# A change to a kernel

A Trainium2 kernel in Tile for eight cores. Each change is traced through the code before it is run; then its result is given, and at the end why.

## The inputs

From the reference program:

~~~python
D_MODEL = 1024
BATCH = 1
SEQ = 512
DEPTH = 1
CTX_LEN = 256
GRID_W = 64
CONV_DIM = D_MODEL
CONV_K = 31
SSM_EXPAND = 2
SSM_INNER = SSM_EXPAND * D_MODEL
SSM_HEAD_DIM = 64
SSM_HEADS = SSM_INNER // SSM_HEAD_DIM
SSM_GROUPS = 8
SSM_HPG = SSM_HEADS // SSM_GROUPS
SSM_STATE = 128
SSM_CONV_K = 5
SSM_CHUNK = 128
SSM_GN = SSM_GROUPS * SSM_STATE
XBC_DIM = SSM_INNER + 2 * SSM_GN
D_FF = 4 * D_MODEL
N_BRANCH = 2
COL_XBC = 0
COL_DT = COL_XBC + XBC_DIM
COL_Z = COL_DT + 2 * SSM_HEADS
COL_GLU = COL_Z + SSM_INNER
COL_GATE = COL_GLU + 2 * CONV_DIM
PROJ_DIM = COL_GATE + N_BRANCH * D_MODEL
EPS = 1e-6
kernel_name = "hybrid_conformer_ssd_prefix_dit_block"
F32 = jnp.float32
_first_inputs = setup_float32
_narrow_inputs = setup_float32
~~~

The reference program's inputs, by name, type and shape, before any split over the cores:

~~~text
x: bfloat16 [1, 512, 1024]
c: bfloat16 [1, 1024]
ctx: bfloat16 [1, 256, 1024]
c_ctx: bfloat16 [1024]
w_ada: bfloat16 [1, 1024, 6144]
b_ada: bfloat16 [1, 6144]
norm1_w: bfloat16 [1, 1024]
norm2_w: bfloat16 [1, 1024]
w_in: bfloat16 [1, 1024, 10304]
conv_dw_w: bfloat16 [1, 31, 1024]
conv_dw_b: bfloat16 [1, 1024]
conv_ln_w: bfloat16 [1, 1024]
conv_ln_b: bfloat16 [1, 1024]
w_conv_out: bfloat16 [1, 1024, 1024]
b_conv_out: bfloat16 [1, 1024]
ssm_conv_w: bfloat16 [1, 5, 4096]
ssm_conv_b: bfloat16 [1, 4096]
ssm_dt_bias: bfloat16 [1, 2, 32]
ssm_a_log: bfloat16 [1, 2, 32]
ssm_d: bfloat16 [1, 32]
ssm_norm_w: bfloat16 [1, 2048]
w_ssm_out: bfloat16 [1, 2048, 1024]
w_o: bfloat16 [1, 1024, 1024]
w_mlp1: bfloat16 [1, 1024, 4096]
w_mlp2: bfloat16 [1, 4096, 1024]
final_norm_w: bfloat16 [1024]
~~~

## The kernel

This version passes the check below. Parts that the changes do not touch are left out, as marked.

~~~python
from concourse import mybir, bass
AF = mybir.ActivationFunctionType
ALU = mybir.AluOpType
BF = mybir.dt.bfloat16
F32 = mybir.dt.float32
AX8 = ("core_a", "core_b", "hbm")
GRP = [list(range(8))]
EPS = 1e-6
RSQ = AF.Abs_reciprocal_sqrt
NPE = 9
DG31 = [(0, 3), (3, 2), (5, 4)]
SPL = [0, 640, 608, 544, 640, 640]
NEG = -1.0e30
COL_DT, COL_Z, COL_GLU, COL_GATE = 4096, 4160, 6208, 8256
def input_shard_spec():
    return {
        "w_conv_out": (None, None, AX8),
        "w_ssm_out": (None, None, AX8),
        "w_o": (None, None, AX8),
        "w_mlp1": (None, None, AX8),
        "w_mlp2": (None, AX8, None),
        "conv_dw_w": (None, None, AX8),
# ... lines 23 to 31 left out
def kernel(tc, ins, outs):
    ET = mybir.EngineType
    with tc.manual_schedule(engines={ET.PE, ET.Activation, ET.DVE, ET.SP}):
        body(tc, ins, outs)
def body(tc, ins, outs):
    nc = tc.nc
    V, S, G, T, Q = nc.vector, nc.scalar, nc.gpsimd, nc.tensor, nc.sync
    out = outs[0]
    nstream = [0]
    def coll(dst, src, dst_sync=None, **pat):
        nstream[0] += 1
        red = "reduce" in pat
        dsync = dst if dst_sync is None else dst_sync
        with tc.collective(replica_groups=GRP, shared_outs=[dsync], shared_ins=[src] if red else [],
                           sems=1, stream="s%d" % nstream[0]) as cc:
            (recv,) = cc.sems
            n = cc.remote_dma_broadcast_einops(dst, src, remote_sem=recv, **pat)
            cc.wait_inc(recv, n, acquire=[dsync], acquire_for_writing=[src] if red else [])
    with tc.sbuf_pool(name="sb", bufs=1) as sb, tc.psum_pool(name="ps", bufs=8) as pp:
        share = {"xpad": "g2b", "xn0": "uT", "xn1": "t1", "xn2": "uT", "xn3": "t1", "XR": "xsb", "XL": "wGb", "XC": "wGa", "acc": "wada1", "yall0": "xsb", "yall1": "wbig", "x1a0": "hT", "x1a1": "wxs", "oall0": "dg31", "oall1": "xp",
                 "mall0": "wada2", "sacc": "yz", "saccb": "un", "saccg": "offs", "mall1": "wada1", "part0": "wz", "part1": "xw", "fin0": "Lsum", "fin1": "Mt", "fin2": "wada2", "fin3": "wada1", "oall2": "xsb", "oall3": "wbig", "hid0": "dg5", "hid1": "wB"}
        def st(shape, dt, name):
            return sb.tile(shape, dt, name=name, tag=share.get(name, name))
        def pst():
            return pp.tile([128, 512], F32, name="ps", tag="ps")
        def pst_bf():
            return pp.tile([128, 1024], BF, name="psb", tag="ps")
# ... lines 59 to 68 left out
        S.activation(out=tbl[:, 3:4], in_=epst[0:1, :], func=AF.Tanh)
# ... lines 70 to 83 left out
        def win(tile, off, n):
            Q.dma_start(out=tile[:], in_=ins["w_in"][0, :, bass.ds(pid * n + off, n)].rearrange("(k p) c -> p k c", p=128))
# ... lines 86 to 106 left out
        def warm(n):
            pw = pst()
            for i in range(n):
                T.matmul(pw[:], lhsT=zz[:, 0:128], rhs=zz[:], start=True, stop=True)
        warm(6)
        pA = pst_bf()
        T.transpose(pA[:, 0:16], vecA[:], ident[0:16, 0:16])
        vA = st([128, 26], F32, "vA")
        V.tensor_copy(out=vA[:, 0:16], in_=pA[:, 0:16])
        csil = st([128, 8, 2], BF, "csil")
        tc2 = st([128, 16], F32, "tc2")
        S.activation(out=tc2[:], in_=vA[:, 0:16], func=AF.Tanh, scale=0.5)
        S.activation(out=tbl[:, 0:1], in_=epst[0:1, :], func=RSQ)
        V.scalar_tensor_tensor(out=csil[:].rearrange("p k n -> p n k"), in0=tc2[:].rearrange("p (n k) -> p n k", n=2), scalar=1.0, in1=vA[:, 0:16].rearrange("p (n k) -> p n k", n=2), op0=ALU.add, op1=ALU.mult)
        warm(6)
        ssx = st([128, 2, 6], F32, "ssx")
        rx = st([128, 6], F32, "rx")
        junk = st([128, 768], BF, "junk")
        junk2 = st([128, 512], BF, "junk2")
        hT = st([128, 8, 768], BF, "hT")
        def sq_tile(t):
            n = SPL[t]
            if n == 0:
                V.scalar_tensor_tensor(out=hT[:, 0:2, 0:512], in0=xsb[:, t, :].rearrange("p (a b) -> p a b", a=2), scalar=1.0 / 1024, in1=xsb[:, t, :].rearrange("p (a b) -> p a b", a=2), op0=ALU.mult, op1=ALU.mult, accum_out=ssx[:, 1, t:t + 1])
                S.activation(out=rx[:, t:t + 1], in_=ssx[:, 1, t:t + 1], func=RSQ, bias=epst[:])
                return
            S.activation(out=junk[:, 0:n], in_=xsb[:, t, 0:n], func=AF.Square, scale=1.0 / 32, accum_out=ssx[:, 0, t:t + 1])
            V.scalar_tensor_tensor(out=junk2[:, 0:1024 - n], in0=xsb[:, t, n:1024], scalar=1.0 / 1024, in1=xsb[:, t, n:1024], op0=ALU.mult, op1=ALU.mult, accum_out=ssx[:, 1, t:t + 1])
        def rx_tiles(a, b):
            V.scalar_tensor_tensor(out=rx[:, a:b], in0=ssx[:, 0, a:b], scalar=EPS, in1=ssx[:, 1, a:b], op0=ALU.add, op1=ALU.add)
            S.activation(out=rx[:, a:b], in_=rx[:, a:b], func=RSQ)
        def diag_tile(t):
            V.tensor_scalar(out=xsb[:, t, :], in0=xsb[:, t, :], scalar1=rx[:, t:t + 1], scalar2=None, op0=ALU.mult)
        s1 = st([128, 8, 2], F32, "s1")
        def hT_mm(ps, tiles, j0):
            for j, t in enumerate(tiles):
                for kt in range(8):
                    T.transpose(ps[kt][:, (j0 + j) * 128:(j0 + j + 1) * 128], xsb[:, t, kt * 128:(kt + 1) * 128], ident[:])
        def hT_evac(ps, lo, w, n):
            for kt in range(8):
                p = ps[kt]
                if kt in (0, 2, 4, 5, 7):
                    V.tensor_scalar(out=hT[:, kt, lo:lo + w], in0=p[:, 0:w], scalar1=s1[:, kt, n:n + 1], scalar2=modA[:, kt, n:n + 1], op0=ALU.mult, op1=ALU.add)
                else:
                    S.activation(out=hT[:, kt, lo:lo + w], in_=p[:, 0:w], func=AF.Identity, scale=s1[:, kt, n:n + 1], bias=modA[:, kt, n:n + 1])
        sq_tile(0)
        sq_tile(1)
        diag_tile(0)
        T.transpose(pA[:, 16:18], vecA2[:], ident[0:2, 0:2])
        V.tensor_copy(out=vA[:, 16:18], in_=pA[:, 16:18])
# ... lines 157 to 164 left out
        V.scalar_tensor_tensor(out=modo[:], in0=pm[:, 0:4].rearrange("p (b n) -> p b n", b=2), scalar=0.5, in1=vA[:, 16:18].unsqueeze(2).to_broadcast([128, 2, 2]), op0=ALU.mult, op1=ALU.add)
        modA = st([128, 16, 2], F32, "modA")
        T.transpose(pA[:, 18:26], vecA3[:], ident[0:8, 0:8])
        V.tensor_copy(out=vA[:, 18:26], in_=pA[:, 18:26])
        coll(modA[:].rearrange("p (r b) n -> p r (b n)", r=8), modo[:].rearrange("p b n -> p (b n)"), repeat="R p f -> S p R f")
        wGa = st([128, 8, 128], BF, "wGa")
        wB = st([128, 8, 128], BF, "wB")
# ... lines 172 to 206 left out
        Q.dma_start(out=w2[:], in_=ins["w_mlp2"][0].rearrange("(k p) c -> p k c", p=128))
        wso = st([128, 16, 128], BF, "wso")
        Q.dma_start(out=wso[:], in_=ins["w_ssm_out"][0].rearrange("(k p) c -> p k c", p=128))
        w1 = st([128, 8, 512], BF, "w1")
        Q.dma_start(out=w1[:], in_=ins["w_mlp1"][0].rearrange("(k p) c -> p k c", p=128))
# ... lines 212 to 225 left out
        V.scalar_tensor_tensor(out=s1[:], in0=modA[:, 8:16, :], scalar=1.0, in1=vA[:, 18:26].unsqueeze(2).to_broadcast([128, 8, 2]), op0=ALU.add, op1=ALU.mult)
        ps = [pst_bf() for kt in range(8)]
        def keep(n):
            for i in range(n):
                T.transpose(ps[7][:, 512:640], zz[:, 0:128], ident[:])
# ... lines 231 to 236 left out
        S.activation(out=tbl[:, 1:2], in_=epst[0:1, :], func=AF.Tanh)
# ... lines 238 to 268 left out
        def inproj(i, ctx):
            p = pst()
            n, lo, dst = (256, 512, 518) if ctx else (512, 0, 2)
            for kt in range(8):
                T.matmul(p[:, 0:n], lhsT=wt[i](kt), rhs=hT[:, kt, lo:lo + n], start=(kt == 0), stop=(kt == 7))
            if True:
                S.activation(out=xp[:, i, dst:dst + n], in_=p[:, 0:n], func=AF.Copy)
            else:
                V.tensor_copy(out=xp[:, i, dst:dst + n], in_=p[:, 0:n])
        def hT_ctx(kts):
            for kt in kts:
                p = pst_bf()
                for j in range(2):
                    T.transpose(p[:, j * 128:(j + 1) * 128], xsb[:, 4 + j, kt * 128:(kt + 1) * 128], ident[:])
                if kt in (1, 3, 5, 7):
                    V.tensor_scalar(out=hT[:, kt, 512:768], in0=p[:, 0:256], scalar1=s1[:, kt, 1:2], scalar2=modA[:, kt, 1:2], op0=ALU.mult, op1=ALU.add)
                else:
                    S.activation(out=hT[:, kt, 512:768], in_=p[:, 0:256], func=AF.Identity, scale=s1[:, kt, 1:2], bias=modA[:, kt, 1:2])
# ... lines 287 to 292 left out
        V.tensor_copy(out=vC[:], in_=pC[:, 0:32])
        vCh = st([128, 31], F32, "vCh")
        V.tensor_scalar(out=vCh[:], in0=vC[:, 0:31], scalar1=0.5, scalar2=None, op0=ALU.mult)
        vCb = st([128, 31], BF, "vCb")
        V.tensor_copy(out=vCb[:], in_=vCh[:])
        dg31 = st([128, NPE, 128], BF, "dg31")
        def build31(lo, n):
            G.tensor_tensor(out=dg31[:, lo:lo + n, :], in0=ident[:].unsqueeze(1).to_broadcast([128, n, 128]), in1=vCb[:, lo:lo + n].unsqueeze(2).to_broadcast([128, n, 128]), op=ALU.mult)
        for lo, n in DG31[:2]:
            build31(lo, n)
        cB = st([128, 2, 4, 128], BF, "cB")
        V.tensor_copy(out=cB[0:64], in_=sel[0:64].unsqueeze(1).unsqueeze(3).to_broadcast([64, 2, 4, 128]))
        V.tensor_copy(out=cB[64:128], in_=mB[64:128].unsqueeze(2).to_broadcast([64, 2, 4, 128]))
        XL = st([128, 4, 2, 128], BF, "XL")
        V.tensor_copy(out=XL[:].rearrange("p c d q -> p c (d q)"), in_=mA[:].rearrange("p d q -> p (d q)").unsqueeze(1).to_broadcast([128, 4, 256]))
        tg = st([128, 512], BF, "tg")
        S.activation(out=tg[:], in_=pb[:], func=AF.Tanh, scale=0.5)
        for t in (4, 5):
            sq_tile(t)
        V.scalar_tensor_tensor(out=rx[:, 4:6], in0=ssx[:, 0, 4:6], scalar=EPS, in1=ssx[:, 1, 4:6], op0=ALU.add, op1=ALU.add)
# ... lines 313 to 317 left out
        V.scalar_tensor_tensor(out=up[:, :, 15:79], in0=tg[:].rearrange("p (s t) -> p s t", s=8), scalar=1.0, in1=pa[:].rearrange("p (s t) -> p s t", s=8), op0=ALU.add, op1=ALU.mult)
        for t in (4, 5):
            diag_tile(t)
        inproj(2, False)
        pB = pst_bf()
        T.transpose(pB[:, 0:20], vecB[0:20, :], ident[0:20, 0:20])
        vB = st([128, 48], F32, "vB")
        vBb = st([128, 20], BF, "vBb")
        V.tensor_copy(out=vBb[:], in_=pB[:, 0:20])
        dg5 = st([128, 20, 128], BF, "dg5")
        for lo in (10, 15, 0, 5):
            G.tensor_tensor(out=dg5[:, lo:lo + 5, :], in0=ident[:].unsqueeze(1).to_broadcast([128, 5, 128]), in1=vBb[:, lo:lo + 5].unsqueeze(2).to_broadcast([128, 5, 128]), op=ALU.mult)
        id16 = st([128, 16], BF, "id16")
        selS = st([128, 4, 16, 4], BF, "selS")
# ... lines 332 to 339 left out
        acc = st([128, 2, 512], F32, "acc")
        def taps(lo, hi):
            for j in range(lo, hi):
                a = acc[:, (j - NPE) % 2].rearrange("p (s t) -> p s t", s=8)
                if j == NPE:
                    V.tensor_scalar(out=a, in0=up[:, :, j:j + 64], scalar1=vCh[:, j:j + 1], scalar2=vC[:, 31:32], op0=ALU.mult, op1=ALU.add)
                elif j == NPE + 1:
                    V.tensor_scalar(out=a, in0=up[:, :, j:j + 64], scalar1=vCh[:, j:j + 1], scalar2=None, op0=ALU.mult)
                else:
                    V.scalar_tensor_tensor(out=a, in0=up[:, :, j:j + 64], scalar=vCh[:, j:j + 1], in1=a, op0=ALU.mult, op1=ALU.add)
        S.activation(out=tbl[:, 2:3], in_=epst[0:1, :], func=AF.Softplus)
        taps(NPE, NPE + 2)
        inproj(0, False)
        hT_ctx(range(8))
        XR = st([128, 4, 2, 4, 128], BF, "XR")
        for c in range(4):
            (S.copy if c < 1 else G.tensor_copy)(out=XR[:, c].rearrange("p d h q -> p (d h q)"), in_=cB[:].rearrange("p d h q -> p (d h q)"))
        inproj(1, False)
        taps(NPE + 2, NPE + 6)
        pdt = pst()
# ... lines 360 to 363 left out
        V.tensor_tensor(out=dtb[:], in0=pdt[:, 0:48].rearrange("p (t i) -> p t i", t=6), in1=smallb[:, 1, :].unsqueeze(1).to_broadcast([128, 6, 8]), op=ALU.add)
        dt = st([128, 6, 8], F32, "dt")
        S.activation(out=dt[:], in_=dtb[:], func=AF.Softplus)
        dtc = st([128, 4, 8], F32, "dtc")
        dta = st([128, 6, 8], F32, "dta")
        V.scalar_tensor_tensor(out=dta[:], in0=dt[:], scalar=-1.0, in1=aexp[:].unsqueeze(1).to_broadcast([128, 6, 8]), op0=ALU.mult, op1=ALU.mult)
        V.tensor_scalar(out=dtc[:], in0=dt[:, 0:4, :], scalar1=1e-30, scalar2=None, op0=ALU.max)
        lnd = st([128, 4, 8], F32, "lnd")
        S.activation(out=lnd[:], in_=dtc[:], func=AF.Ln)
        inproj(3, False)
        pB = pst_bf()
        T.transpose(pB[:, 0:48], vecB[0:48, :], ident[0:48, 0:48])
        inproj(2, True)
        taps(NPE + 6, NPE + 10)
        V.tensor_copy(out=vB[:], in_=pB[:, 0:48])
        pc = pst()
        cum6 = pc[:, 0:48].rearrange("p (t i) -> p t i", i=8)
        tot6 = pc[:, 48:96].rearrange("p (t i) -> p t i", i=8)
        T.matmul(cum6[:, :, 0:4], lhsT=tri[:, 0, :], rhs=dta[:, :, 0:4], start=True, stop=True)
        T.matmul(cum6[:, :, 4:8], lhsT=tri[:, 1, :], rhs=dta[:, :, 4:8], start=True, stop=True)
        T.matmul(tot6, lhsT=tri[:, 2, :], rhs=dta[:], start=True, stop=True)
        E = st([128, 112], F32, "E")
        cums = st([128, 12, 8], F32, "cums")
        V.tensor_copy(out=cums[:].rearrange("p t i -> p (t i)"), in_=pc[:, 0:96])
        ex = st([128, 6, 8], F32, "ex")
        V.tensor_tensor(out=ex[:], in0=cums[:, 6:12], in1=cums[:, 0:6], op=ALU.subtract)
        V.tensor_tensor(out=ex[:, 4, 0:4], in0=ex[:, 4, 0:4], in1=cums[:, 11, 0:4], op=ALU.add)
        V.tensor_tensor(out=ex[:, 5, 4:8], in0=ex[:, 5, 4:8], in1=cums[:, 10, 4:8], op=ALU.add)
        S.activation(out=E[:, 0:64].rearrange("p (u t i) -> p u t i", u=2, i=8), in_=pc[:, 0:96].rearrange("p (u t i) -> p u t i", u=2, i=8)[:, :, 0:4], func=AF.Exp)
        S.activation(out=E[:, 64:112], in_=ex[:].rearrange("p t i -> p (t i)"), func=AF.Exp)
# ... lines 394 to 396 left out
        V.tensor_copy(out=cv5[:, 0], in_=cum4)
        V.tensor_tensor(out=cv5[:, 1], in0=lnd[:].rearrange("p t (d h) -> p t d h", d=2), in1=cum4, op=ALU.subtract)
        r1 = st([128, 8, 2, 4], F32, "r1")
        V.tensor_copy(out=parts[:, :, :, 0:4], in_=cv[:])
        V.tensor_tensor(out=r1[:], in0=cv[:], in1=parts[:, :, :, 0:4], op=ALU.subtract)
        V.tensor_copy(out=parts[:, :, :, 4:8], in_=r1[:])
        V.tensor_tensor(out=parts[:, :, :, 8:12], in0=r1[:], in1=parts[:, :, :, 4:8], op=ALU.subtract)
        wgt = st([128, 6, 8], BF, "wgt")
        V.tensor_tensor(out=wgt[:], in0=E[:, 64:112].rearrange("p (t i) -> p t i", i=8), in1=dt[:], op=ALU.mult)
        inproj(0, True)
        inproj(1, True)
        pT = [pst_bf(), pst_bf()]
        for cd in range(8):
            T.transpose(pT[cd // 4][0:64, (cd % 4) * 128:(cd % 4 + 1) * 128], parts[:, cd].rearrange("p y a -> p (y a)"), ident[:])
        XC = st([32, 8, 128], BF, "XC")
# ... lines 412 to 415 left out
        for c in range(4):
            for d in range(2):
                (G if c > 1 and d == 1 else V).tensor_tensor(out=XR[0:32, c, d], in0=XC[:, 2 * c + d, :].unsqueeze(1).to_broadcast([32, 4, 128]), in1=cB[0:32, d], op=ALU.mult)
        taps(NPE + 10, NPE + 14)
        Lsum = st([128, 4, 4, 128], BF, "Lsum")
        def segs(c):
            Lt = []
            for d in range(2):
                pS = pst()
                T.matmul(pS[:], lhsT=XL[:, c, d, :], rhs=XR[:, c, d].rearrange("p h q -> p (h q)"), start=True, stop=True)
                L = sb.tile([128, 4, 128], BF, name="L", tag="L%d" % d, bufs=2)
                S.activation(out=L[:].rearrange("p h q -> p (h q)"), in_=pS[:], func=AF.Exp)
                Lt.append(L)
            G.tensor_tensor(out=Lsum[:, c], in0=Lt[0][:], in1=Lt[1][:], op=ALU.add)
# ... lines 430 to 441 left out
        V.tensor_tensor(out=acc[:, 0], in0=pu[:], in1=acc[:, 0], op=ALU.add)
        V.tensor_tensor(out=uc[:], in0=acc[:, 0], in1=acc[:, 1], op=ALU.add)
# ... lines 444 to 452 left out
        BT = st([128, 768], BF, "BT")
        CT = st([128, 512], BF, "CT")
# ... lines 455 to 457 left out
        S.activation(out=BT[:, 0:512], in_=p[:], func=AF.Silu, bias=vB[:, 20:21])
# ... lines 459 to 461 left out
        S.activation(out=BT[:, 512:768], in_=p[:, 0:256], func=AF.Silu, bias=vB[:, 20:21])
# ... lines 463 to 465 left out
        S.activation(out=CT[:], in_=p[:], func=AF.Silu, bias=vB[:, 21:22])
        xtok = st([128, 6, 256], BF, "xtok")
        def xsconv(pr):
            p = pst()
            T.matmul(p[:].rearrange("p (t c) -> p t c", t=2), lhsT=ones[0:1, :], rhs=xsb_row[:].unsqueeze(1).to_broadcast([1, 2, 256]), start=True, stop=False)
            for tt in range(2):
                t = pr * 2 + tt
                off = t * 128 if t < 4 else 516 + (t - 4) * 128
                for i in range(2):
                    o = p[:, tt * 256 + i * 128:tt * 256 + (i + 1) * 128]
                    for j in range(5):
                        T.matmul(o, lhsT=xp[:, i, off + j:off + j + 128], rhs=dg5[:, 5 * i + j, :], start=False, stop=(tt == 1 and i == 1 and j == 4))
            S.activation(out=xtok[:, pr * 2:pr * 2 + 2, :].rearrange("p t c -> p (t c)"), in_=p[:], func=AF.Silu)
        gts = [st([128, 512], BF, "g%d" % i) for i in range(2)]
        pgs = {}
        def gate_mm(k, lo, n, a, b):
            if a == 0:
                pgs[k, lo] = pst()
            for kt in range(a, b):
                T.matmul(pgs[k, lo][:, 0:n], lhsT=(wgs, wgc)[k][:, kt, :], rhs=hT[:, kt, lo:lo + n], start=(kt == 0), stop=(kt == 7))
        def gate(k, lo, n, a=0):
            if a or (k, lo) not in pgs:
                gate_mm(k, lo, n, a, 8)
            p = pgs[k, lo]
            g = gts[k][:, lo:lo + n]
            S.activation(out=g, in_=p[:, 0:n], func=AF.Tanh, scale=0.5)
            V.tensor_scalar(out=g, in0=g, scalar1=0.5, scalar2=0.5, op0=ALU.mult, op1=ALU.add)
# ... lines 493 to 495 left out
        def xweight(eng, t, d):
            eng.tensor_tensor(out=xw[:, t, d], in0=xtok[:, t, :].rearrange("p (h e) -> p h e", h=4),
                              in1=wgt[:, t, 4 * d:4 * d + 4].unsqueeze(2).to_broadcast([128, 4, 64]), op=ALU.mult)
# ... lines 499 to 505 left out
        for t in range(4):
            T.matmul(pcb[:, t * 128:(t + 1) * 128], lhsT=BT[:, t * 128:(t + 1) * 128], rhs=CT[:, t * 128:(t + 1) * 128], start=True, stop=True)
        cbT = st([128, 4, 128], BF, "cbT")
        S.activation(out=cbT[:].rearrange("p t q -> p (t q)"), in_=pcb[:], func=AF.Copy)
        Btok = st([128, 6, 128], BF, "Btok")
        pt = pst_bf()
        for t in range(6):
            T.transpose(pt[:, t * 128:(t + 1) * 128], BT[:, t * 128:(t + 1) * 128], ident[:])
        S.activation(out=Btok[:].rearrange("p t n -> p (t n)"), in_=pt[:, 0:768], func=AF.Copy)
        pt = pst_bf()
        for t in range(4):
            T.transpose(pt[:, t * 128:(t + 1) * 128], uc[:, t * 128:(t + 1) * 128], ident[:])
        ucv = st([128, 4, 128], BF, "ucv")
        S.activation(out=ucv[:].rearrange("p t c -> p (t c)"), in_=pt[:, 0:512], func=AF.Copy)
        Mt = st([128, 4, 4, 128], BF, "Mt")
        def decay_cb(t):
            V.tensor_tensor(out=Mt[:, t], in0=Lsum[:, t], in1=cbT[:, t, :].unsqueeze(1).to_broadcast([128, 4, 128]), op=ALU.mult)
# ... lines 523 to 527 left out
        bsta = st([128, 8, 24], F32, "bsta")
        coll(bsta[:], bst[:].rearrange("p t k -> p (t k)"), repeat="R p f -> S p R f")
        E2 = st([128, 3, 2, 4], F32, "E2")
        for i in range(3):
# ... lines 532 to 536 left out
        for t in (4, 5):
            T.matmul(pX[:], lhsT=Btok[:, t, :], rhs=xw[:, t].rearrange("p d h e -> p (d h e)"), start=(t == 4), stop=(t == 5))
        S.activation(out=Hst[:, 0].rearrange("p d c -> p (d c)"), in_=pX[:], func=AF.Copy)
        xweight(G, 1, 1)
        zs = st([128, 4, 256], BF, "zs")
        zp = {}
        def z_mm(t):
            if t % 2 == 0:
                zp[t // 2] = pst()
            tt = t % 2
            for kt in range(8):
                T.matmul(zp[t // 2][:, tt * 256:(tt + 1) * 256], lhsT=hT[:, kt, t * 128:(t + 1) * 128], rhs=wz[:, kt, :], start=(kt == 0), stop=(kt == 7))
        def z_act(pr):
            p = zp[pr]
            S.activation(out=zs[:, pr * 2:pr * 2 + 2, :].rearrange("p t c -> p (t c)"), in_=p[:], func=AF.Silu)
        pst_s = {}
        def state_mm(i):
            p = pst()
            pst_s[i] = p
            for d, t in ((0, i), (1, 3 - i)):
                T.matmul(p[:, d * 256:(d + 1) * 256], lhsT=Btok[:, t, :], rhs=xw[:, t, d].rearrange("p h e -> p (h e)"), start=True, stop=True)
        tmps = {}
        def state_mul(i):
            tmps[i] = sb.tile([128, 512], F32, name="stp", tag="stp", bufs=1)
            src = pX[:].rearrange("p (i e) -> p i e", i=8) if i == 0 else Hst[:, i].rearrange("p d (h e) -> p (d h) e", h=4)
            V.tensor_tensor(out=tmps[i][:].rearrange("p (i e) -> p i e", i=8), in0=src,
                            in1=E2[:, i].rearrange("p d h -> p (d h)").unsqueeze(2).to_broadcast([128, 8, 64]), op=ALU.mult)
        def state_add(i):
            V.tensor_tensor(out=Hst[:, i + 1].rearrange("p d c -> p (d c)"), in0=tmps[i][:], in1=pst_s[i][:], op=ALU.add)
        decay_cb(2)
        xweight(V, 3, 1)
        xweight(G, 2, 1)
        state_mul(0)
        z_mm(0)
        state_mm(0)
        z_mm(1)
        z_act(0)
        state_add(0)
        xweight(V, 2, 0)
        state_mm(1)
        state_mm(2)
        mv = st([128, 4, 2], F32, "mv")
        bview = bsta[:].rearrange("p r (t k) -> p t r k", t=4)
        for t in range(4):
            V.bn_aggr(out=mv[:, t, :], in_=bview[:, t])
        V.tensor_scalar(out=mv[:, :, 1], in0=mv[:, :, 1], scalar1=EPS, scalar2=None, op0=ALU.add)
        G.tensor_tensor(out=mv[:, :, 1], in0=mv[:, :, 1], in1=mhalf[:], op=ALU.pow)
        state_mul(1)
        decay_cb(3)
        state_add(1)
        nmr = st([128, 4], F32, "nmr")
        V.scalar_tensor_tensor(out=nmr[:], in0=mv[:, :, 0], scalar=-1.0, in1=mv[:, :, 1], op0=ALU.mult, op1=ALU.mult)
        un = st([128, 4, 128], BF, "un")
        for t in range(2):
            S.activation(out=un[:, t, :], in_=ucv[:, t, :], func=AF.Identity, scale=mv[:, t, 1:2], bias=nmr[:, t:t + 1])
        state_mul(2)
        vBn = st([128, 16], BF, "vBn")
        V.tensor_copy(out=vBn[:], in_=vB[:, 32:48])
        for k in range(4):
            G.tensor_tensor(out=wso[:, 4 * k:4 * k + 4, :], in0=wso[:, 4 * k:4 * k + 4, :], in1=vBn[:, 4 * k:4 * k + 4].unsqueeze(2).to_broadcast([128, 4, 128]), op=ALU.mult)
        state_add(2)
        z_mm(2)
        z_mm(3)
        ssy = st([128, 4], F32, "ssy")
        yT = [st([128, 516], BF, "yT%d" % i) for i in range(2)]
        yall = [st([128, 8, 516], BF, "yall%d" % i) for i in range(2)]
        offs = st([128, 4, 8, 64], BF, "offs")
        yz = st([128, 4, 256], BF, "yz")
        po, py = {}, {}
        def y_off(t):
            po[t] = pst()
            for d, i in ((0, t), (1, 3 - t)):
                T.matmul(po[t][:, d * 256:(d + 1) * 256], lhsT=CT[:, t * 128:(t + 1) * 128], rhs=Hst[:, i, d, :], start=True, stop=True)
            if t == 1:
                for i in range(8):
                    S.activation(out=offs[:, t, i, :], in_=po[t][:, i * 64:(i + 1) * 64], func=AF.Copy, scale=E[:, t * 8 + i:t * 8 + i + 1])
                return
            V.tensor_tensor(out=offs[:, t], in0=po[t][:].rearrange("p (i e) -> p i e", i=8), in1=E[:, t * 8:(t + 1) * 8].unsqueeze(2).to_broadcast([128, 8, 64]), op=ALU.mult)
        def y_diag(t):
            py[t] = pst()
            for h in range(4):
                o = py[t][:, h * 64:(h + 1) * 64]
                T.matmul(o, lhsT=dgD[:, h, :], rhs=xtok[:, t, h * 64:(h + 1) * 64], start=(h == 0), stop=False)
                T.matmul(o, lhsT=Mt[:, t, h, :], rhs=xtok[:, t, h * 64:(h + 1) * 64], start=False, stop=False)
        def y_sum(t):
            for d in range(2):
                T.matmul(py[t][:, 0:256], lhsT=ident[:], rhs=offs[:, t, 4 * d:4 * d + 4, :].rearrange("p h e -> p (h e)"), start=False, stop=(d == 1))
            V.tensor_tensor(out=yz[:, t, :], in0=py[t][:, 0:256], in1=zs[:, t, :], op=ALU.mult)
        def y_sq(t):
            S.activation(out=junk[:, 0:256], in_=yz[:, t, :], func=AF.Square, accum_out=ssy[:, t:t + 1])
        def y_out(t):
            pt = pst_bf()
            for i in range(2):
                T.transpose(pt[:, i * 128:(i + 1) * 128], yz[:, t, i * 128:(i + 1) * 128], ident[:])
            hf, lo = t // 2, (t % 2) * 128
            S.activation(out=yT[hf][:, 0:512].rearrange("p (i c) -> p i c", i=2)[:, :, lo:lo + 128], in_=pt[:, 0:256].rearrange("p (i c) -> p i c", i=2), func=AF.Copy)
            if t in (0, 3):
                sl = ssy[:, 2 * hf:2 * hf + 2]
                V.tensor_copy(out=yT[hf][:, 512:514], in_=sl)
                V.tensor_tensor(out=yT[hf][:, 514:516], in0=sl, in1=yT[hf][:, 512:514], op=ALU.subtract)
                coll(yall[hf][:], yT[hf][:], repeat="R p f -> S p R f")
        y_off(1)
        y_off(2)
        y_diag(1)
        pt = pst_bf()
        for t in range(2):
            T.transpose(pt[:, t * 128:(t + 1) * 128], un[:, t, :], ident[:])
        uT = st([128, 512], BF, "uT")
        ptu = pt
        uall = st([128, 8, 512], BF, "uall")
        def u_send(hf):
            tok = slice(hf * 256, (hf + 1) * 256)
            S.activation(out=uT[:, tok], in_=ptu[:, tok], func=AF.Silu, scale=vB[:, 22:23], bias=vB[:, 23:24])
            coll(uall[:, :, tok], uT[:, tok], repeat="R p f -> S p R f")
        u_send(0)
        z_act(1)
        y_diag(0)
        y_off(0)
        y_diag(2)
        gate_mm(0, 0, 256, 0, 4)
        y_sum(1)
        y_sum(0)
        y_diag(3)
        y_off(3)
        for t in range(2, 4):
            V.tensor_scalar(out=un[:, t, :], in0=ucv[:, t, :], scalar1=mv[:, t, 0:1], scalar2=mv[:, t, 1:2], op0=ALU.subtract, op1=ALU.mult)
        y_sq(1)
        y_out(1)
        gate_mm(0, 0, 256, 4, 8)
        y_sq(0)
        y_out(0)
        y_sum(2)
        gate_mm(1, 0, 256, 0, 4)
        y_sum(3)
        gate_mm(1, 0, 256, 4, 8)
        for t in range(2, 4):
            T.transpose(ptu[:, t * 128:(t + 1) * 128], un[:, t, :], ident[:])
        y_sq(2)
        y_sq(3)
        y_out(2)
        y_out(3)
        u_send(1)
        pm2 = pst()
        for k in range(4):
            for kt in range(8):
                T.matmul(pm2[:, k:k + 1], lhsT=wada2[:, kt, k, :], rhs=csil[:, kt, 0:1], start=(kt == 0), stop=(kt == 7))
        pxc = pst_bf()
        for t in range(4):
            T.transpose(pxc[:, t * 128:(t + 1) * 128], xcol[:, t, :], ident[:])
        gate(0, 0, 256)
        gate(1, 0, 256)
        modB = st([128, 4], F32, "modB")
        V.scalar_tensor_tensor(out=modB[:], in0=pm2[:, 0:4], scalar=0.5, in1=vB[:, 28:32], op0=ALU.mult, op1=ALU.add)
        modBa = st([128, 8, 4], F32, "modBa")
        coll(modBa[:], modB[:], repeat="R p f -> S p R f")
        s2 = st([128, 1], F32, "s2")
        V.scalar_tensor_tensor(out=s2[:], in0=modB[:, 2:3], scalar=1.0, in1=vB[:, 27:28], op0=ALU.add, op1=ALU.mult)
        gs2 = st([128, 1], F32, "gs2")
        V.tensor_tensor(out=gs2[:], in0=modB[:, 0:1], in1=s2[:], op=ALU.mult)
        xTo = st([128, 512], BF, "xTo")
        V.tensor_copy(out=xTo[:], in_=pxc[:, 0:512])
        xTs = st([128, 512], BF, "xTs")
        V.tensor_scalar(out=xTs[:], in0=pxc[:, 0:512], scalar1=s2[:], scalar2=None, op0=ALU.mult)
        t1 = st([128, 512], BF, "t1")
        def conv_out(hf):
            lo = hf * 256
            p = pst()
            for kt in range(8):
                T.matmul(p[:, 0:256], lhsT=wco[:, kt, :], rhs=uall[:, kt, lo:lo + 256], start=(kt == 0), stop=(kt == 7))
            return p
        def conv_gate(hf, p):
            tok = slice(hf * 256, (hf + 1) * 256)
            V.scalar_tensor_tensor(out=t1[:, tok], in0=p[:, 0:256], scalar=vB[:, 24:25], in1=gts[1][:, tok], op0=ALU.add, op1=ALU.mult)
        x1tt = st([128, 4, 128], BF, "x1tt")
        sst = st([128, 4], F32, "sst")
        x1a = [st([128, 8, 256], BF, "x1a%d" % i) for i in range(2)]
        mall = [st([128, 8, 256], BF, "mall%d" % i) for i in range(2)]
        sqa = [st([128, 8, 2], F32, "sqa%d" % i) for i in range(2)]
        hid = [st([128, 4, 256], BF, "hid%d" % i) for i in range(2)]
        part = [st([128, 2, 1024], BF, "part%d" % i) for i in range(2)]
        fin = [st([128, 1024], BF, "fin%d" % i) for i in range(4)]
        xpad = st([128, 1024], BF, "xpad")
        oall = [st([64, 8, 256], BF, "oall%d" % i) for i in range(4)]
        ov = out[0].rearrange("(h j s a) (b c) -> h j (a b) s c", h=2, j=2, s=8, c=256)
        r2s = {}
        def hold(*dsts):
            for d in dsts:
                V.memset(d, 0.0)
        tbl2 = st([1, 3], F32, "tbl2")
        def table(i, func):
            S.activation(out=tbl2[:, i - 2:i - 1], in_=epst[0:1, :], func=func)
        table(2, RSQ)
        def merge(hf, pt1, mid=None):
            tok = slice(hf * 256, (hf + 1) * 256)
            ya = yall[hf]
            ry = st([128, 2], F32, "ry%d" % hf)
            V.tensor_reduce(out=ry[:], in_=ya[:, :, 512:516].rearrange("p r (i t) -> p t r i", i=2), axis=mybir.AxisListType.XY, op=ALU.add)
            if hf == 1:
                shift_w1(0)
                shift_w1(1)
            S.activation(out=ry[:], in_=ry[:], func=RSQ, scale=1.0 / 2048, bias=epst[:])
            if hf == 0:
                table(3, AF.Tanh)
            if hf == 0:
                conv_gate(hf, pt1)
            ryp = st([128, 2, 2], BF, "ryp%d" % hf)
            V.tensor_copy(out=ryp[:, 0, :], in_=ry[:])
            V.tensor_tensor(out=ryp[:, 1, :], in0=ry[:], in1=ryp[:, 0, :], op=ALU.subtract)
            p = pst()
            prb = pst()
            for kk in range(16):
                if hf == 1 and kk == 4:
                    conv_gate(1, conv_out(1))
                if kk == 6 and mid is not None:
                    mid()
                if kk == 13:
                    for t in range(2):
                        for i in range(2):
                            T.matmul(prb[:, t * 128:(t + 1) * 128], lhsT=ryp[:, i, t:t + 1].to_broadcast([128, 128]), rhs=ident[:], start=(i == 0), stop=(i == 1))
                r, i = kk // 2, kk % 2
                T.matmul(p[:, 0:256], lhsT=wso[:, kk, :], rhs=ya[:, r, i * 256:(i + 1) * 256], start=(kk == 0), stop=(kk == 15))
            gsr = st([128, 256], F32, "gsr%d" % hf)
            V.tensor_tensor(out=gsr[:], in0=prb[:, 0:256], in1=gts[0][:, tok], op=ALU.mult)
            mT = st([128, 256], BF, "mT%d" % hf)
            V.tensor_tensor(out=mT[:], in0=p[:, 0:256], in1=gsr[:], op=ALU.mult)
            V.tensor_tensor(out=mT[:], in0=mT[:], in1=t1[:, tok], op=ALU.add)
            coll(mall[hf][:], mT[:], repeat="R p f -> S p R f")
        def w_out(hf):
            tok = slice(hf * 256, (hf + 1) * 256)
            p = pst()
            for kt in range(8):
                T.matmul(p[:, 0:256], lhsT=wo[:, kt, :], rhs=mall[hf][:, kt, :], start=(kt == 0), stop=(kt == 7))
            x1s = st([128, 256], BF, "x1s%d" % hf)
            V.scalar_tensor_tensor(out=x1s[:], in0=p[:, 0:256], scalar=gs2[:], in1=xTs[:, tok], op0=ALU.mult, op1=ALU.add)
            x1 = st([128, 256], BF, "x1%d" % hf)
            V.scalar_tensor_tensor(out=x1[:], in0=p[:, 0:256], scalar=modB[:, 0:1], in1=xTo[:, tok], op0=ALU.mult, op1=ALU.add)
            coll(x1a[hf][:], x1s[:], repeat="R p f -> S p R f")
            return x1
        def x1_rows(hf, x1):
            pt = pst_bf()
            for t in range(2):
                T.transpose(pt[:, t * 128:(t + 1) * 128], x1[:, t * 128:(t + 1) * 128], ident[:])
            for t in range(2):
                S.activation(out=junk[:, 0:128], in_=pt[:, t * 128:(t + 1) * 128], func=AF.Square, accum_out=sst[:, 2 * hf + t:2 * hf + t + 1])
            V.tensor_copy(out=x1tt[:, 2 * hf:2 * hf + 2, :].rearrange("p t c -> p (t c)"), in_=pt[:, 0:256])
            coll(sqa[hf][:], sst[:, 2 * hf:2 * hf + 2], repeat="R p f -> S p R f")
        pml = {}
        def mlp1(hf, pr, mid=None, at=(1, 0)):
            p = pst()
            pml[hf, pr] = p
            for m in range(2):
                mt = 2 * pr + m
                for kt in range(8):
                    if mid is not None and (m, kt) == at:
                        mid()
                    T.matmul(p[:, m * 256:(m + 1) * 256], lhsT=w1[:, kt, mt * 128:(mt + 1) * 128], rhs=x1a[hf][:, kt, :], start=(kt == 0 and m == 0), stop=(kt == 7 and m == 1))
        rinvs = {}
        rits = {}
        def rows_a(hf):
            ms = st([128, 2], F32, "ms%d" % hf)
            V.reduce_sum(out=ms[:], in_=sqa[hf][:].rearrange("p r t -> p t r"), axis=mybir.AxisListType.X)
            V.tensor_scalar(out=ms[:], in0=ms[:], scalar1=1.0 / 1024, scalar2=EPS, op0=ALU.mult, op1=ALU.add)
            r2 = st([128, 2], F32, "r2%d" % hf)
            V.reciprocal(out=r2[:], in_=ms[:])
            r2s[hf] = r2
            rs = st([128, 2], F32, "rs%d" % hf)
            S.activation(out=rs[:], in_=ms[:], func=RSQ)
            rit = st([128, 2], BF, "rit%d" % hf)
            V.tensor_tensor(out=rit[:], in0=ms[:], in1=rs[:], op=ALU.mult)
            rits[hf] = rit
        def rows_b(hf):
            rit = rits[hf]
            p = pst()
            for t in range(2):
                T.matmul(p[:, t * 128:(t + 1) * 128], lhsT=rit[:, t:t + 1].to_broadcast([128, 128]), rhs=ident[:], start=True, stop=True)
            rinvb = st([128, 256], BF, "rinvb%d" % hf)
            S.activation(out=rinvb[:], in_=p[:, 0:256], func=AF.Copy)
            rinvs[hf] = rinvb
        def relu2(hf):
            for pr in range(2):
                p = pml[hf, pr]
                o = hid[hf][:, 2 * pr:2 * pr + 2, :].rearrange("p m t -> p (m t)")
                rl = sb.tile([128, 512], BF, name="rl", tag="rl", bufs=2)
                for m in range(2):
                    mt = 2 * pr + m
                    V.scalar_tensor_tensor(out=rl[:, m * 256:(m + 1) * 256], in0=rinvs[hf][:], scalar=csc[:, mt:mt + 1], in1=p[:, m * 256:(m + 1) * 256], op0=ALU.mult, op1=ALU.add)
                if pr == 0:
                    S.activation(out=rl[:], in_=rl[:], func=AF.Relu)
                    S.activation(out=o, in_=rl[:], func=AF.Square)
                else:
                    V.scalar_tensor_tensor(out=o, in0=rl[:], scalar=0.0, in1=rl[:], op0=ALU.max, op1=ALU.mult)
        def mlp2(hf, t):
            r2 = r2s[hf]
            last = hf == 1 and t == 1
            for i, (lo, n) in enumerate([(0, 512), (512, 256), (768, 256)] if last else [(0, 512), (512, 512)]):
                p = pst()
                for mt in range(4):
                    T.matmul(p[:, 0:n], lhsT=hid[hf][:, mt, t * 128:(t + 1) * 128], rhs=w2g[:, mt, lo:lo + n], start=(mt == 0), stop=(mt == 3))
                    if last and i == 0 and mt == 1:
                        final_sq(0)
                        final_norm(0)
                o = part[hf][:, t, lo:lo + n]
                if last:
                    V.scalar_tensor_tensor(out=o, in0=p[:, 0:n], scalar=r2[:, t:t + 1], in1=xpad[:, lo:lo + n], op0=ALU.mult, op1=ALU.add)
                elif i == 0:
                    S.activation(out=o, in_=p[:, 0:n], func=AF.Copy, scale=r2[:, t:t + 1])
                else:
                    V.tensor_scalar(out=o, in0=p[:, 0:n], scalar1=r2[:, t:t + 1], scalar2=None, op0=ALU.mult)
                if last:
                    h = slice(lo, lo + n)
                    coll(fin[3][:, h], part[hf][:, t, h], rearrange="R (S a) c -> S (R a) c")
            if not last:
                own = part[hf][:, t, bass.ds(pidv * 128, 128)]
                V.tensor_tensor(out=own, in0=own, in1=x1tt[:, 2 * hf + t, :], op=ALU.add)
            if not last:
                coll(fin[2 * hf + t][:], part[hf][:, t, :], rearrange="R (S a) c -> S (R a) c")
        x2s, ss2s = {}, {}
        xns = {}
        def final_sum(g):
            x2s[g] = pst()
            x2 = x2s[g]
            for b in range(4):
                T.matmul(x2[0:64, 0:256], lhsT=selS[:, b].rearrange("p a b -> p (a b)"), rhs=fin[g][:, b * 256:(b + 1) * 256], start=(b == 0), stop=(b == 3))
        def final_sq(g):
            x2 = x2s[g]
            ss2 = st([64, 1], F32, "ss2%d" % g)
            ss2s[g] = ss2
            S.activation(out=junk[0:64, 0:256], in_=x2[0:64, 0:256], func=AF.Square, scale=1.0 / 32, accum_out=ss2[:])
            xns[g] = st([64, 256], F32, "xn%d" % g)
            V.tensor_tensor(out=xns[g][:], in0=x2[0:64, 0:256], in1=finw[0:64, :], op=ALU.mult)
        def final_norm(g):
            hf, t = g // 2, g % 2
            p = pst()
            T.matmul(p[0:64, 0:1], lhsT=blk4[0:64].rearrange("p a b -> p (a b)")[:, 0:64], rhs=ss2s[g][:], start=True, stop=True)
            rf = st([64, 1], F32, "rf%d" % g)
            S.activation(out=rf[:], in_=p[0:64, 0:1], func=RSQ, bias=epst[0:64, :])
            xo = st([64, 256], BF, "xo%d" % g)
            V.tensor_scalar(out=xo[:], in0=xns[g][:], scalar1=rf[:], scalar2=None, op0=ALU.mult)
            coll(oall[g][:], xo[:], repeat="R p f -> S p R f")
            Q.dma_start(out=ov[hf, t], in_=oall[g][:])
        pt1 = conv_out(0)
        gate_mm(0, 256, 256, 0, 5)
        merge(0, pt1)
        gate(0, 256, 256, 5)
        hold(sqa[0][0:1, 0, 0:1], x1a[1][0:1, 0, 0:1])
        gate(1, 256, 256)
        table(4, RSQ)
        modBb = st([128, 2, 8], BF, "modBb")
        V.tensor_copy(out=modBb[:, 1, :], in_=modBa[:, :, 3])
        csc = st([128, 4], F32, "csc")
        sacc = st([128, 512], F32, "sacc")
        saccb = st([128, 512], BF, "saccb")
        saccg = st([128, 2, 512], BF, "saccg")
        onesc = st([128, 1], BF, "onesc")
        V.memset(onesc[:], 1.0)
        def shift_w1(kt):
            sc = modBa[:, kt, 1:2]
            if kt == 0:
                V.tensor_scalar(out=sacc[:], in0=w1[:, 0, :], scalar1=sc, scalar2=None, op0=ALU.mult)
            else:
                o = saccb if kt == 5 else sacc
                V.scalar_tensor_tensor(out=o[:], in0=w1[:, kt, :], scalar=sc, in1=sacc[:], op0=ALU.mult, op1=ALU.add)
        def shift_sum():
            pcs = pst()
            for mt in range(4):
                T.matmul(pcs[:, mt:mt + 1], lhsT=saccb[:, mt * 128:(mt + 1) * 128], rhs=onesc[:], start=True, stop=False)
                for j in range(2):
                    T.matmul(pcs[:, mt:mt + 1], lhsT=saccg[:, j, mt * 128:(mt + 1) * 128], rhs=onesc[:], start=False, stop=(j == 1))
            V.tensor_copy(out=csc[:], in_=pcs[:, 0:4])
        for j in range(2):
            G.tensor_scalar(out=saccg[:, j], in0=w1[:, 6 + j, :], scalar1=modBa[:, 6 + j, 1:2], scalar2=None, op0=ALU.mult)
        x1_ = {}
        merge(1, None, lambda: x1_.update({0: w_out(0)}))
        hold(sqa[1][0:1, 0, 0:1], fin[0][0:1, 0:1], fin[1][0:1, 0:1])
        g2b = st([128, 1024], BF, "g2b")
        def gate2(nh):
            pg = pst()
            for kt in range(4):
                T.matmul(pg[:, kt * 128:(kt + 1) * 128], lhsT=modBb[:, 1, nh * 4 + kt:nh * 4 + kt + 1].to_broadcast([128, 128]), rhs=ident[:], start=True, stop=True)
            S.activation(out=g2b[:, nh * 512:(nh + 1) * 512], in_=pg[:], func=AF.Copy)
        gate2(0)
        gate2(1)
        shift_w1(2)
        shift_w1(3)
        shift_w1(4)
        pf = pst()
        T.matmul(pf[:, 0:256], lhsT=sel4[:].rearrange("p a b -> p (a b)"), rhs=finr[:], start=True, stop=True)
        finw = st([128, 256], BF, "finw")
        S.activation(out=finw[:], in_=pf[:, 0:256], func=AF.Copy)
        x1_rows(0, x1_[0])
        shift_w1(5)
        w2g = st([128, 4, 1024], BF, "w2g")
        mlp1(0, 0, lambda: x1_.update({1: w_out(1)}), (1, 6))
        mlp1(0, 1, lambda: (rows_a(0), shift_sum(), x1_rows(1, x1_[1])))
        rows_b(0)
        for mt in range(4):
            eng = V if mt < 2 else G
            eng.tensor_tensor(out=w2g[:, mt, :], in0=w2[:, mt, :], in1=g2b[:], op=ALU.mult)
        mlp1(1, 0)
        rows_a(1)
        relu2(0)
        mlp1(1, 1)
        rows_b(1)
        relu2(1)
        G.memset(xpad[:], 0.0)
        mlp2(0, 0)
        mlp2(0, 1)
        V.tensor_copy(out=xpad[:, bass.ds(pidv * 128, 128)], in_=x1tt[:, 3, :])
        mlp2(1, 0)
        final_sum(0)
        mlp2(1, 1)
        final_sum(1)
        final_sq(1)
        final_sum(2)
        final_norm(1)
        final_sq(2)
        final_sum(3)
        final_norm(2)
        final_sq(3)
        final_norm(3)
~~~

## The check

Each version is built for the chip and then run in the instruction-level simulator with its race detector on. The run must end, and the outputs must be finite and agree with the reference within bounds. A version can fail by a data race, a semaphore race, a deadlock, NaN or inf, wrong values, a read of memory that it has not written, or a refusal by the build. The simulator fills memory that was never written with NaN and refuses most reads of bytes that still belong to an earlier tile. Tile gives a tile its slot at its first write; tiles of one tag take their slots in the order in which the code first writes them, while other ready work may be reordered; a deadlock over slots is found when the kernel is built.

## Change 1, to the kernel above

~~~diff
--- before.py
+++ after.py
@@ -597,9 +597,8 @@
         state_add(2)
         z_mm(2)
         z_mm(3)
-        ssy = st([128, 4], F32, "ssy")
-        yT = [st([128, 516], BF, "yT%d" % i) for i in range(2)]
-        yall = [st([128, 8, 516], BF, "yall%d" % i) for i in range(2)]
+        yT = [st([128, 258], F32, "yT%d" % i) for i in range(2)]
+        yall = [st([128, 8, 258], F32, "yall%d" % i) for i in range(2)]
         offs = st([128, 4, 8, 64], BF, "offs")
         yz = st([128, 4, 256], BF, "yz")
         po, py = {}, {}
@@ -623,18 +622,17 @@
                 T.matmul(py[t][:, 0:256], lhsT=ident[:], rhs=offs[:, t, 4 * d:4 * d + 4, :].rearrange("p h e -> p (h e)"), start=False, stop=(d == 1))
             V.tensor_tensor(out=yz[:, t, :], in0=py[t][:, 0:256], in1=zs[:, t, :], op=ALU.mult)
         def y_sq(t):
-            S.activation(out=junk[:, 0:256], in_=yz[:, t, :], func=AF.Square, accum_out=ssy[:, t:t + 1])
+            S.activation(out=junk[:, 0:256], in_=yz[:, t, :], func=AF.Square, accum_out=yT[t // 2][:, (t % 2) * 129 + 128:(t % 2) * 129 + 129])
         def y_out(t):
             pt = pst_bf()
             for i in range(2):
                 T.transpose(pt[:, i * 128:(i + 1) * 128], yz[:, t, i * 128:(i + 1) * 128], ident[:])
-            hf, lo = t // 2, (t % 2) * 128
-            S.activation(out=yT[hf][:, 0:512].rearrange("p (i c) -> p i c", i=2)[:, :, lo:lo + 128], in_=pt[:, 0:256].rearrange("p (i c) -> p i c", i=2), func=AF.Copy)
-            if t in (0, 3):
-                sl = ssy[:, 2 * hf:2 * hf + 2]
-                V.tensor_copy(out=yT[hf][:, 512:514], in_=sl)
-                V.tensor_tensor(out=yT[hf][:, 514:516], in0=sl, in1=yT[hf][:, 512:514], op=ALU.subtract)
-                coll(yall[hf][:], yT[hf][:], repeat="R p f -> S p R f")
+            hf, lo = t // 2, (t % 2) * 129
+            S.activation(out=yT[hf][:, lo:lo + 128].bitcast(BF), in_=pt[:, 0:256], func=AF.Copy)
+            if hf == 0:
+                coll(yall[0][:, :, lo:lo + 129], yT[0][:, lo:lo + 129], repeat="R p f -> S p R f")
+            elif t == 3:
+                coll(yall[1][:], yT[1][:], repeat="R p f -> S p R f")
         y_off(1)
         y_off(2)
         y_diag(1)
@@ -693,10 +691,6 @@
         V.scalar_tensor_tensor(out=s2[:], in0=modB[:, 2:3], scalar=1.0, in1=vB[:, 27:28], op0=ALU.add, op1=ALU.mult)
         gs2 = st([128, 1], F32, "gs2")
         V.tensor_tensor(out=gs2[:], in0=modB[:, 0:1], in1=s2[:], op=ALU.mult)
-        xTo = st([128, 512], BF, "xTo")
-        V.tensor_copy(out=xTo[:], in_=pxc[:, 0:512])
-        xTs = st([128, 512], BF, "xTs")
-        V.tensor_scalar(out=xTs[:], in0=pxc[:, 0:512], scalar1=s2[:], scalar2=None, op0=ALU.mult)
         t1 = st([128, 512], BF, "t1")
         def conv_out(hf):
             lo = hf * 256
@@ -730,7 +724,7 @@
             tok = slice(hf * 256, (hf + 1) * 256)
             ya = yall[hf]
             ry = st([128, 2], F32, "ry%d" % hf)
-            V.tensor_reduce(out=ry[:], in_=ya[:, :, 512:516].rearrange("p r (i t) -> p t r i", i=2), axis=mybir.AxisListType.XY, op=ALU.add)
+            V.tensor_reduce(out=ry[:], in_=ya[:].rearrange("p r (t q) -> p t r q", t=2)[:, :, :, 128], axis=mybir.AxisListType.X, op=ALU.add)
             if hf == 1:
                 shift_w1(0)
                 shift_w1(1)
@@ -754,7 +748,7 @@
                         for i in range(2):
                             T.matmul(prb[:, t * 128:(t + 1) * 128], lhsT=ryp[:, i, t:t + 1].to_broadcast([128, 128]), rhs=ident[:], start=(i == 0), stop=(i == 1))
                 r, i = kk // 2, kk % 2
-                T.matmul(p[:, 0:256], lhsT=wso[:, kk, :], rhs=ya[:, r, i * 256:(i + 1) * 256], start=(kk == 0), stop=(kk == 15))
+                T.matmul(p[:, 0:256], lhsT=wso[:, kk, :], rhs=ya[:, r].bitcast(BF).rearrange("p (t q) -> p t q", t=2)[:, :, i * 128:(i + 1) * 128], start=(kk == 0), stop=(kk == 15))
             gsr = st([128, 256], F32, "gsr%d" % hf)
             V.tensor_tensor(out=gsr[:], in0=prb[:, 0:256], in1=gts[0][:, tok], op=ALU.mult)
             mT = st([128, 256], BF, "mT%d" % hf)
@@ -875,8 +869,12 @@
             coll(oall[g][:], xo[:], repeat="R p f -> S p R f")
             Q.dma_start(out=ov[hf, t], in_=oall[g][:])
         pt1 = conv_out(0)
+        merge(0, pt1)
+        xTo = st([128, 512], BF, "xTo")
+        V.tensor_copy(out=xTo[:], in_=pxc[:, 0:512])
+        xTs = st([128, 512], BF, "xTs")
+        V.tensor_scalar(out=xTs[:], in0=pxc[:, 0:512], scalar1=s2[:], scalar2=None, op0=ALU.mult)
         gate_mm(0, 256, 256, 0, 5)
-        merge(0, pt1)
         gate(0, 256, 256, 5)
         hold(sqa[0][0:1, 0, 0:1], x1a[1][0:1, 0, 0:1])
         gate(1, 256, 256)
@@ -896,13 +894,16 @@
             else:
                 o = saccb if kt == 5 else sacc
                 V.scalar_tensor_tensor(out=o[:], in0=w1[:, kt, :], scalar=sc, in1=sacc[:], op0=ALU.mult, op1=ALU.add)
+        pcs = []
+        def shift_sum_g():
+            pcs.append(pst())
+            for mt in range(4):
+                for j in range(2):
+                    T.matmul(pcs[0][:, mt:mt + 1], lhsT=saccg[:, j, mt * 128:(mt + 1) * 128], rhs=onesc[:], start=(mt == 0 and j == 0), stop=False)
         def shift_sum():
-            pcs = pst()
             for mt in range(4):
-                T.matmul(pcs[:, mt:mt + 1], lhsT=saccb[:, mt * 128:(mt + 1) * 128], rhs=onesc[:], start=True, stop=False)
-                for j in range(2):
-                    T.matmul(pcs[:, mt:mt + 1], lhsT=saccg[:, j, mt * 128:(mt + 1) * 128], rhs=onesc[:], start=False, stop=(j == 1))
-            V.tensor_copy(out=csc[:], in_=pcs[:, 0:4])
+                T.matmul(pcs[0][:, mt:mt + 1], lhsT=saccb[:, mt * 128:(mt + 1) * 128], rhs=onesc[:], start=False, stop=(mt == 3))
+            V.tensor_copy(out=csc[:], in_=pcs[0][:, 0:4])
         for j in range(2):
             G.tensor_scalar(out=saccg[:, j], in0=w1[:, 6 + j, :], scalar1=modBa[:, 6 + j, 1:2], scalar2=None, op0=ALU.mult)
         x1_ = {}
@@ -924,6 +925,7 @@
         finw = st([128, 256], BF, "finw")
         S.activation(out=finw[:], in_=pf[:, 0:256], func=AF.Copy)
         x1_rows(0, x1_[0])
+        shift_sum_g()
         shift_w1(5)
         w2g = st([128, 4, 1024], BF, "w2g")
         mlp1(0, 0, lambda: x1_.update({1: w_out(1)}), (1, 6))
@@ -948,8 +950,8 @@
         final_sum(1)
         final_sq(1)
         final_sum(2)
+        final_sq(2)
         final_norm(1)
-        final_sq(2)
         final_sum(3)
         final_norm(2)
         final_sq(3)
~~~

### Trace

1. Hunks in order.
 - a: `ssy` goes; `yT`, `yall` become F32 with 258 columns (tags yT0/yT1, xsb, wbig).
 - b: `y_sq` sends its row sums into `yT`; `y_out` writes through a bf16 view; half 0 is broadcast in two slices, one more collective.
 - c: `xTo`, `xTs` leave their place, so the PSUM tile `pxc` lives longer.
 - d: `merge` reduces column 128 of each token tile.
 - e: the `wso` matmul reads a bitcast view of `yall`.
 - f: `merge(0, pt1)` precedes `gate_mm(0, 256, 256, 0, 5)`, and `xTo`/`xTs` follow `merge(0)`.
 - g: `shift_sum` is split; one PSUM tile is held from `shift_sum_g` to `shift_sum`.
 - h: `shift_sum_g()` is called after `x1_rows(0)`.
 - i: `final_sq(2)` moves before `final_norm(1)`.

2. Sizes. Old `yT`: 516 × 2 = 1032 bytes; new: 258 × 4 = 1032. Old `yall`: 8 × 1032 = 8256; new: the same. The tags xsb and wbig keep their sizes, and `ssy` has no printed user left after `y_out` loses it.

3. Are all sent bytes written? For t=1, `y_sq(1)` writes column 1·129+128 = 257 of `yT[0]`. `y_out(1)` has lo=129 and writes fp32 columns 129..256, which are 256 bf16 elements for the 256 columns of `pt`. The broadcast sends 129:258, that is 129..257. For t=0, `y_sq(0)` writes column 128, `y_out(0)` writes 0..127, and 0:129 is sent. For half 1, `y_sq(2)` writes 128 and `y_sq(3)` writes 257, both before `y_out(2)` (0..127) and `y_out(3)` (129..256), which sends 0..257. Each send is preceded by its `y_sq`: the code has `y_sq(1)`, `y_out(1)`, `y_sq(0)`, `y_out(0)`, `y_sq(2)`, `y_sq(3)`, `y_out(2)`, `y_out(3)`. No column is sent unwritten.

4. Is the new accumulator target legal? The ACTIVATE accumulator lands in fp32 SBUF, as `ssy` was, at byte 512 or 1028, both multiples of 4. The bf16 view starts at byte 0 or 516, a multiple of 2. The Trainium skill's SBUF page asks only that an operand start at a multiple of its element size. The `pt` reads are bf16 from PSUM, which ScalarE may read. Legal.

5. Does the layout match the reader? `y_out` stores element i·128+c within the token tile, because `pt[:, i*128:(i+1)*128]` holds block i. The reader takes `ya[:, r].bitcast(BF)`, 516 bf16, splits it with t=2 into q=258, then takes `i*128:(i+1)*128`. For kk=0: r=0, i=0, q 0..127 of both tiles. For kk=7: r=3, i=1, q 128..255. For kk=15: r=7, i=1. The last two bf16 of each 258 are the fp32 sum and are never read as data. The result is [128, 2, 128] in (t, c) order, 256 columns, and output column t·128+c is the token index, as before. The output operand is a flat `p[:, 0:256]` against a 3-D moving operand; counts agree (256 = 256), and each is expressible as start and step/count pairs. Whether the builder compares dimension by dimension is not shown.

6. The reduction: `rearrange("p r (t q) -> p t r q", t=2)` gives q = 129, index 128 gives [128, 2, 8], and X reduces the eight ranks to [128, 2] for `ry`. Previously a bf16 high and low part were summed over XY; now one exact fp32 value is summed. The scale 1/2048 matches SSM_INNER. The values are at least as accurate.

7. Could packed bf16 pairs read as fp32 make a NaN? The collective moves equal dtypes, and an fp32 with an all-ones exponent would need its upper bf16 to be inf or NaN already. Finite `yz` closes it.

8. The split broadcast. Can the first send land in a slot still in use? `yall0` shares xsb after `xsb` and `XR`. The printed `XR` matmuls are in `segs`; lines 430 to 441 are left out, and `segs` is not called in print. The old send came only a few instructions later, after `y_out(0)`, and the work between (`gate_mm`, `y_sq(0)`) touches neither. Each `coll` names its slice as `shared_outs` and takes a stream of its own (`nstream[0] += 1`). `u_send` already sends two column slices of one `uall` in the same way. `merge(0)` reads all of `yall[0]`, so it depends on both acquires. Meanwhile ACT writes columns 0..128 of `yT[0]` while 129..257 is being sent: disjoint bytes.

9. The moved `xTo`/`xTs`. Who reads them? Only `w_out`, first called through `mid` in `merge(1)`; they are assigned after `merge(0)`, and the closures look names up at call time. `s2` is written earlier. `merge(0)` uses neither.

10. Does the longer life of `pxc` starve PSUM? Take `pxc` as tile n. After it come `pt1` (n+1), `p` (n+2), `prb` (n+3) of `merge(0)`, then `pgs[0,256]` (n+4) and `pgs[1,256]` (n+5). Vector reads `pxc` right after `merge(0)`. Tile n+8 comes in `merge(1)`: `p` (n+6), conv_out(1) (n+7), w_out(0) (n+8). Even if TensorE needed n's slot at n+8, the Vector reads of `pxc` lie before it in code, waiting on nothing later. No cycle.

11. `gate_mm` after `merge(0)`: it reads `hT`, whose tag goes to `x1a0` only in `w_out(0)`, later. The call `gate(0, 256, 256, 5)` still continues kt 5..7 of `pgs[0, 256]`. `merge(0)` needs gate columns 0:256 only, written by `gate(0, 0, 256)` and `gate(1, 0, 256)`.

12. `shift_sum_g`: only (mt=0, j=0) has start. Is column 1 then garbage? The Trainium skill's PSUM page says a first_mm matmul clears the bits of the whole 2 KiB bank in the quadrants written, and a matmul without it overwrites where the bit is clear. M=128, so all four quadrants clear. mt=0: j=0 sets column 0, j=1 adds. mt=1: j=0 overwrites, j=1 adds. mt=3: likewise. Later `shift_sum` adds `saccb` to columns 0..3, bits set. Each column gets three terms, as before. The bank belongs to `pcs` alone, so no other start clears it, and matmuls complete in program order.

13. Readiness: `saccg` is written by GpSimd and `onesc` by Vector before `merge(1)`, hence before `shift_sum_g`. `saccb` is written by `shift_w1(5)` before `shift_sum` runs inside `mlp1(0, 1)`.

14. Slots while `pcs` (n) is held: `pml[0,0]` n+1, w_out(1) n+2, `pml[0,1]` n+3. `shift_sum` then runs, followed by x1_rows(1) n+4, rows_b(0) n+5, `pml[1,0]` n+6, `pml[1,1]` n+7, rows_b(1) n+8. The copy to `csc` releases `pcs` well before n+8, and `relu2(0)` precedes n+7, releasing `pml[0,0]` before n+9.

15. `final_sq(2)` early: `final_sum(2)` stands before it. `xn2` shares tag uT with `xn0`, whose last read is in `final_norm(0)`, inside `mlp2(1, 1)`, earlier. `xn1` (t1) is still read by `final_norm(1)`, and `xn3` takes t1 only in `final_sq(3)`. `fin[2]` comes from `mlp2(1, 0)`, which no `final_norm(1)` result gates on any core. No cycle.

16. Weighing: no fault was found. The riskiest new access is the bitcast strided read of `yall` against a flat output; `yT[hf][:, lo:lo + 128].bitcast(BF)` and q=258 agree element for element. The residual doubt is builder strictness on shapes. The forecast is a pass.

Verdict before the run: it passes the check (chance of passing: 83 in 100).

### Result

The version passed the check.

## Why change 1 passed

A near version produced NaN or inf:

~~~text
concourse.bass_interp.WorkerFailure: Worker process crashed during simulation: 3 (exit code 1), 5 (exit code 1), 6 (exit code 1), 7 (exit code 1)
Worker 3 raised bass_rust.NonfiniteError: yT0_1042 has 1 nan elements, 0.0030281007751937986%
(The other workers' errors are in this exception's `raised`, and on stderr.)
~~~

From that version to this one (the hunks that bear on the fault; 2 others are left out):

~~~diff
--- before.py
+++ after.py
@@ -598,6 +598,6 @@
         z_mm(2)
         z_mm(3)
-        yT = [st([128, 516], BF, "yT%d" % i) for i in range(2)]
-        yall = [st([128, 8, 516], BF, "yall%d" % i) for i in range(2)]
+        yT = [st([128, 258], F32, "yT%d" % i) for i in range(2)]
+        yall = [st([128, 8, 258], F32, "yall%d" % i) for i in range(2)]
         offs = st([128, 4, 8, 64], BF, "offs")
         yz = st([128, 4, 256], BF, "yz")
@@ -623,13 +623,13 @@
             V.tensor_tensor(out=yz[:, t, :], in0=py[t][:, 0:256], in1=zs[:, t, :], op=ALU.mult)
         def y_sq(t):
-            S.activation(out=junk[:, 0:256], in_=yz[:, t, :], func=AF.Square, accum_out=yT[t // 2][:, (t % 2) * 258 + 256:(t % 2) * 258 + 258].bitcast(F32))
+            S.activation(out=junk[:, 0:256], in_=yz[:, t, :], func=AF.Square, accum_out=yT[t // 2][:, (t % 2) * 129 + 128:(t % 2) * 129 + 129])
         def y_out(t):
             pt = pst_bf()
             for i in range(2):
                 T.transpose(pt[:, i * 128:(i + 1) * 128], yz[:, t, i * 128:(i + 1) * 128], ident[:])
-            hf, lo = t // 2, (t % 2) * 258
-            S.activation(out=yT[hf][:, lo:lo + 256], in_=pt[:, 0:256], func=AF.Copy)
+            hf, lo = t // 2, (t % 2) * 129
+            S.activation(out=yT[hf][:, lo:lo + 128].bitcast(BF), in_=pt[:, 0:256], func=AF.Copy)
             if hf == 0:
-                coll(yall[0][:, :, lo:lo + 258], yT[0][:, lo:lo + 258], repeat="R p f -> S p R f")
+                coll(yall[0][:, :, lo:lo + 129], yT[0][:, lo:lo + 129], repeat="R p f -> S p R f")
             elif t == 3:
                 coll(yall[1][:], yT[1][:], repeat="R p f -> S p R f")
~~~

The easiest place to break is the fp32 sum of squares that travels in the same tile as the bf16 `yz` data. The message names `yT0_1042` with one NaN in 0.0030281…%, which is 1 of 33024 = 128 × 258 elements: the slice `yT[0][:, lo:lo + 258]` that the near version sent, counted as bf16. There `accum_out` wrote an fp32 value through `.bitcast(F32)` into a tile declared `BF`, so the element check saw each sum as two bf16 values. The upper half of a finite fp32 value is finite as bf16, and so is the `yz` data, so the NaN sat in the low half of one row's sum: these are arbitrary mantissa bits, and where the eight that bf16 takes as its exponent are all ones and the seven below them not all zero, they are a bf16 NaN. That four workers are named fits data-dependent bits.

`st([128, 258], F32, "yT%d" % i)` prevents this. Now each row of a half-0 send is seen as 129 fp32 elements: the sum is finite, and a packed pair is non-finite as fp32 only if its upper bf16 already is. `rhs=ya[:, r].bitcast(BF)` stops at q 255, so the sum's halves 256 and 257 are never operands as bf16. The older kernel was protected by `V.tensor_copy(out=yT[hf][:, 512:514], in_=sl)` and the subtraction after it, which split each sum into two genuine bf16 parts before the send.

The deciding rule, that the sent values are tested in the dtype of the slice that the send names (here the tile's declared one), is read from the message's element count and borne out by the repair. The near version on a chip: not run.

The trace in hindsight. The forecast was right. Step 7 decided it: a packed pair read as fp32 needs "its upper bf16 to be inf or NaN already", which is exactly what the F32 declaration turns on; step 5 adds that the sum's two halves are "never read as data". Step 8 rested partly on left-out lines, the calls of `segs` that read `XR`. The result settles the doubt of steps 5 and 16 about a [128, 2, 128] moving operand against the flat `p[:, 0:256]`: the builder accepted it. Step 16 named that bitcast read as the riskiest access, although the near failure arose at the sent `yT` slice.

To carry over. When fp32 and bf16 data are packed into one tile, check which dtype the tile is declared and sent in: fp32 bits sent as bf16 can be seen as NaN, while finite bf16 pairs sent as fp32 cannot.
